# A change to a kernel

A Trainium2 kernel in raw Bass. Each change is traced through the code before it is run; then its result is given, and at the end why.

## The inputs

From the reference program:

~~~python
D_MODEL = 1024
BATCH = 1
SEQ = 512
DEPTH = 2
N_MEM = 256
EPS = 1e-6
D_MIX = D_MODEL
MLA_HEADS = 8
MLA_NOPE = 64
MLA_ROPE = 32
MLA_V = 64
Q_LORA = 256
KV_LORA = 128
ROPE_THETA = 10000.0
Q_BLOCK = 128
MLA_WIDTH = MLA_HEADS * MLA_V
SG_HEADS = 8
SG_WIDTH = D_MIX - MLA_WIDTH
SG_HEAD_DIM = SG_WIDTH // SG_HEADS
CHUNK = 128
MEM_HEADS = 4
MEM_HEAD_DIM = D_MODEL // MEM_HEADS
D_FF = 2816
CONV_W = 3
IN_COLS = Q_LORA + KV_LORA + MLA_ROPE + 2 * SG_WIDTH
kernel_name = "hybrid_mla_gmlp_memory_convffn_encoder"
_drawn_inputs = setup_inputs
def setup_inputs(seed: int = 0) -> dict:
    key = jax.random.key(seed)
    ks = jax.random.split(key, 32)
    def nrm(k, shape, scale):
        return jax.random.normal(k, shape, jnp.float32) * scale
    def gain(k, shape):
        return 1.0 + 0.02 * jax.random.normal(k, shape, jnp.float32)
    L = DEPTH
    x = nrm(ks[0], (BATCH, SEQ, D_MODEL), 1.0)
    mem = nrm(ks[1], (BATCH, N_MEM, D_MODEL), 1.0)
    positions = (jnp.arange(SEQ, dtype=jnp.int32)[None, :]
                 + jax.random.randint(ks[2], (BATCH, 1), 0, 4096, dtype=jnp.int32))
    return {
        "x": x,
        "mem": mem,
        "positions": positions,
        "norm_mix_g": gain(ks[3], (L, D_MODEL)),
        "w_in": nrm(ks[4], (L, D_MODEL, IN_COLS), D_MODEL ** -0.5),
        "q_norm_g": gain(ks[5], (L, Q_LORA)),
        "w_uq": nrm(ks[6], (L, Q_LORA, MLA_HEADS * (MLA_NOPE + MLA_ROPE)), Q_LORA ** -0.5),
        "kv_norm_g": gain(ks[7], (L, KV_LORA)),
        "w_ukv": nrm(ks[8], (L, KV_LORA, MLA_HEADS * (MLA_NOPE + MLA_V)), KV_LORA ** -0.5),
        "sg_ln_g": gain(ks[9], (L, SG_WIDTH)),
        "sg_ln_b": nrm(ks[10], (L, SG_WIDTH), 0.02),
        "sg_w_s": nrm(ks[11], (L, SG_HEADS, CHUNK, CHUNK), 0.5 * CHUNK ** -0.5),
        "sg_b_s": gain(ks[12], (L, SG_HEADS, CHUNK)),
        "out_norm_mla_g": gain(ks[13], (L, MLA_WIDTH)),
        "out_norm_sg_g": gain(ks[14], (L, SG_WIDTH)),
        "w_out": nrm(ks[15], (L, D_MIX, D_MODEL), D_MIX ** -0.5),
        "norm_mem_g": gain(ks[16], (L, D_MODEL)),
        "mem_norm_g": gain(ks[17], (L, D_MODEL)),
        "w_mq": nrm(ks[18], (L, D_MODEL, D_MODEL), D_MODEL ** -0.5),
        "w_mkv": nrm(ks[19], (L, D_MODEL, 2 * D_MODEL), D_MODEL ** -0.5),
        "w_mo": nrm(ks[20], (L, D_MODEL, D_MODEL), D_MODEL ** -0.5),
        "norm_ffn_g": gain(ks[21], (L, D_MODEL)),
        "w_up": nrm(ks[22], (L, D_MODEL, 2 * D_FF), D_MODEL ** -0.5),
        "conv_w": nrm(ks[23], (L, CONV_W, 2 * D_FF), CONV_W ** -0.5),
        "conv_b": nrm(ks[24], (L, 2 * D_FF), 0.02),
        "w_down": nrm(ks[25], (L, D_FF, D_MODEL), D_FF ** -0.5),
        "final_norm_g": gain(ks[26], (D_MODEL,)),
    }
def setup_inputs(seed=0):
    import zlib
    import numpy as np
    out = dict(_drawn_inputs(seed))
    spreads = {}
    factors = {'q_norm_g': 5.062,
     'sg_ln_g': 8.0,
     'sg_ln_b': 8.0,
     'sg_b_s': 4.974,
     'out_norm_mla_g': 3.748,
     'out_norm_sg_g': 3.893,
     'norm_mem_g': 8.0,
     'mem_norm_g': 8.0,
     'norm_ffn_g': 3.752,
     'conv_b': 3.656,
     'final_norm_g': 2.814}
    for name, (base, spread) in spreads.items():
        noise = np.random.default_rng([zlib.crc32(name.encode()), seed]).standard_normal(out[name].shape)
        drawn = base * np.exp(spread * noise) if base else spread * noise
        out[name] = __import__('jax').numpy.asarray(drawn.astype(out[name].dtype))
    for name, factor in factors.items():
        out[name] = (out[name] * factor).astype(out[name].dtype)
    return out
~~~

## The kernel

This version passes the check below. Parts that the changes do not touch are left out, as marked.

~~~python
import numpy as np
from contextlib import ExitStack
import concourse.bass as bass
from concourse import mybir
F32 = mybir.dt.float32
F32R = mybir.dt.float32r
I32 = mybir.dt.int32
ALU = mybir.AluOpType
ACT = mybir.ActivationFunctionType
AXX = mybir.AxisListType.X
P = 128
DEPTH, SEQ, D, N_MEM = 2, 512, 1024, 256
KD = D // P
TT = SEQ // P
EPS = 1e-6
HEADS, NOPE, ROPE, VD = 8, 64, 32, 64
QK = NOPE + ROPE
Q_LORA, KV_LORA = 256, 128
SG, SG_HEADS, SG_HD = 512, 8, 64
MEM_HEADS, MEM_HD = 4, 256
MT = N_MEM // P
D_FF = 2816
FT = D_FF // P
SCALE = float(QK) ** -0.5
MEM_SCALE = float(MEM_HD) ** -0.5
BLK = 1024
RAW, SPLIT = 4, 4
AHEAD = 3
B_LAT = 0
# ... lines 30 to 38 stand in the diff
B_MO = B_MQ + 8
B_UP = (B_MO + 8, B_MO + 8 + 24 + 12)
B_DN = (B_UP[0] + 24, B_UP[1] + 20)
GROUPS = (6, 5)
EARLY = 2
BLOCKS = B_DN[1] + 10
# ... lines 45 to 56 left out
G_MIX, G_Q, G_KV, G_MLA, G_SG, G_MTOK, G_MEM, G_FFN = 0, 8, 10, 11, 15, 19, 27, 35
# ... lines 58 to 60 left out
GAIN = (G_MIX, G_Q, G_KV, G_MLA, G_MTOK, G_MEM, G_FFN)
TWO_PI = 2 * np.pi
PI_A = 6.28125
PI_B = float(np.float32(np.round((TWO_PI - PI_A) * 2 ** 20) / 2 ** 20))
# ... lines 65 to 72 stand in the diff
        self.per_layer, self.start = per_layer, start
    def at(self, layer, n, later=0):
        return layer * self.per_layer + (n + self.start + later * self.per_layer)
def encoder_program(nc, blocks_d, xT_d, memT_d, pos_d, par_d, ln_d, fin_d, freq_d, out_d):
    with ExitStack() as ctx:
        def sb(name, shape, dt=F32):
            return ctx.enter_context(nc.sbuf_tensor(name, shape, dt))
        def sig(name, per_layer, start=0):
            return Signal(ctx, nc, name, per_layer, start)
        x = sb("x", [P, KD, SEQ])
        h_hi = sb("h_hi", [P, KD, SEQ], F32R)
        h_lo = sb("h_lo", [P, KD, SEQ], F32R)
# ... lines 85 to 88 left out
        work = sb("work", [P, 18, SEQ])
        trig = sb("trig", [P, 2, SEQ])
        par = sb("par", [P, NPAR])
        mix_g = sb("mix_g", [P, (DEPTH + 1) * KD])
# ... lines 93 to 101 left out
        cq_hi, cq_lo = arena[:, 24:26, :], arena[:, 26:28, :]
# ... lines 103 to 117 left out
        acc, sq, nv, r0, rs = work[:, 8, :], work[:, 9:11, :], work[:, 11, :], work[:, 12, :], work[:, 13, :]
# ... lines 119 to 121 left out
        rot = work[:, 11:14, :]
        vt = work[:, 14:18, :]
        acc_o, sq_o = work[:, 14, :], work[:, 15:17, :]
        conv = work[:, 0:8, :]
# ... lines 126 to 132 left out
        rsum = work[0:64, 11, :]
        hsum, hrec = small[:, 80:88], small[:, 88:96]
        ms, nms = small[:, 72:76], small[:, 76:80]
        ps = [ctx.enter_context(nc.psum_tensor(f"ps{i}", [P, SEQ], F32)) for i in range(8)]
        BM = (0, 1, 6, 7)
        BA, BB = (0, 1, 2, 3), (4, 5, 6, 7)
        raw_in = [sig(f"raw_in{i}", 16 * BLOCKS // RAW) for i in range(RAW)]
        hi_done = sig("hi_done", BLOCKS)
        lo_done = sig("lo_done", BLOCKS)
        used = sig("used", BLOCKS, SPLIT)
        x_in = [ctx.enter_context(nc.semaphore(f"x_in{i}")) for i in range(KD // 2)]
# ... lines 144 to 148 left out
        out_done = ctx.enter_context(nc.semaphore("out_done"))
# ... lines 150 to 154 left out
        sq_done = sig("sq_done", TILE0[-1])
# ... lines 156 to 160 left out
        y_done = sig("y_done", Y0[-1])
# ... lines 162 to 173 left out
        svh_done = sig("svh_done", 4)
        svl_done = sig("svl_done", 4)
        v_mm = sig("v_mm", TT - 1)
        mq_mm = sig("mq_mm", 6)
        wv_mm = sig("wv_mm", TT - 1)
        vh_done = sig("vh_done", 4)
        vl_done = sig("vl_done", 4)
# ... lines 181 to 192 stand in the diff
        mrecip_done = sig("mrecip_done", MEM_HEADS * TT)
        score_mm = sig("score_mm", HEADS * TT)
        nmax_done = sig("nmax_done", HEADS * TT)
# ... lines 196 to 200 left out
        rsum_done = sig("rsum_done", HEADS)
        hrec_done = sig("hrec_done", HEADS)
        spread = sig("spread", HEADS)
        o_done = sig("o_done", HEADS)
        mix_mm = sig("mix_mm", SG_HEADS // 2 - 1)
        gated = sig("gated", SG_HEADS)
# ... lines 207 to 237 left out
        def q_bank(h):
            return (4, 6)[h] if h < 2 else 4
# ... lines 240 to 243 left out
        def _(sp):
# ... lines 245 to 250 left out
            with sp.Fori(0, DEPTH * BLOCKS // RAW - 1) as i:
                for r in range(RAW):
                    sp.wait_ge(lo_done.sem, i * RAW + (r + 1))
# ... lines 254 to 256 left out
            for t in range(KD):
                sp.wait_ge(out_done, t + 1)
                sp.dma_start(out_d[:, t, :], conv[:, t, :]).then_inc(stored, 16)
            sp.wait_ge(stored, 16 * KD)
        @block.gpsimd
        def _(gp):
# ... lines 263 to 267 left out
            def layer(l):
                def need(s, n):
                    gp.wait_ge(s.sem, s.at(l, n))
# ... lines 271 to 275 left out
                def low(b, i=0, step=0):
                    gp.wait_ge(hi_done.sem, l * BLOCKS + i * step + (b + 1))
                    gp.tensor_tensor(w_lo[:, b % SPLIT, :], raw[:, b % RAW, :], w_hi[:, b % SPLIT, :].bitcast(F32),
                                     ALU.subtract).then_inc(lo_done.sem, 1)
                def lows(b0, n):
                    with gp.Fori(0, n // SPLIT) as i:
                        for r in range(SPLIT):
                            low(b0 + r, i, SPLIT)
# ... lines 284 to 290 stand in the diff
                        .then_inc(roped.sem, 1)
                def rotated_low(h):
                    need(peh_done, h + 1)
                    gp.tensor_tensor(q_lo[64:96, h % 2, :], rot[64:96, 2, :], q_hi[64:96, h % 2, :].bitcast(F32),
                                     ALU.subtract).then_inc(pel_done.sem, 1)
                def gate_low(t):
                    need(svh_done, t + 1)
                    gp.tensor_tensor(sv_lo[:, t, :], vt[:, t, :], sv_hi[:, t, :].bitcast(F32), ALU.subtract)\
                        .then_inc(svl_done.sem, 1)
                lows(0, B_V + AHEAD)
                need(lo_done, B_V + AHEAD)
                for h in range(2):
                    rotate(h)
                    rotated_low(h)
                need(pel_done, 2)
                for b in range(B_V + AHEAD, B_V + 7):
# ... lines 307 to 323 stand in the diff
        @block.scalar
        def _(act):
            act.sem_inc(used.sem, SPLIT)
            for n in range(DEPTH):
                act.dma_start(mix_g[:, KD * n:KD * n + KD], par_d[n, :, G_MIX:G_MIX + KD]).then_inc(gain_in[n > 0], 16)
                if n == 0:
                    act.dma_start(work[64:128, 2, :].bitcast(I32), pos_d.to_broadcast([2 * ROPE, SEQ]))\
                        .then_inc(const_in, 16)
                    act.dma_start(freq[:, :], freq_d).then_inc(const_in, 16)
            act.dma_start(mix_g[:, KD * DEPTH:KD * DEPTH + KD], fin_d).then_inc(gain_in[1], 16)
            def hi_and_square(l, m, t, x_tiles, later=0):
                act.wait_ge(x_ready.sem, x_ready.at(l, x_tiles))
                g = mix_g[:, bass.ds(l * KD + (later * KD + t), 1)] if m == MIX \
                    else par[:, GAIN[m] + t:GAIN[m] + t + 1]
                act.activation(h_hi[:, t, :], x[:, t, :], ACT.Copy, scale=g).then_inc(nhi_done.sem, 1)
                if t == 1 and m > 0:
                    act.wait_ge(nlo_done.sem, nlo_done.at(l, TILE0[m]))
                if t >= 3:
                    act.wait_ge(add_done.sem, add_done.at(l, ADD0[m] + t - 2, later))
                act.activation(acc if t == 0 else sq[:, (t - 1) % 2, :], x[:, t, :], ACT.Square)\
                    .then_inc(sq_done.sem, 1)
            act.wait_ge(gain_in[0], 16)
            for t in range(EARLY):
                hi_and_square(0, MIX, t, t + 1 - 8)
# ... lines 348 to 354 stand in the diff
                    act.wait_ge(s.sem, s.at(l, n))
                def split(b, i=0, step=0):
# ... lines 357 to 361 left out
                    act.activation(w_hi[:, b % SPLIT, :], raw[:, r, :], ACT.Copy).then_inc(hi_done.sem, 1)
                def ahead(b, i=0, step=0):
                    if b + AHEAD < BLOCKS:
                        split(b + AHEAD, i, step)
# ... lines 366 to 377 left out
                def root(m, v=nv):
# ... lines 379 to 383 left out
                    act.activation(r0[:, 0:n], r0[:, 0:n], ACT.Exp, scale=-0.5).then_inc(r0_done.sem, 1)
                def his(m, dst, blocks={}):
                    n = NORM_COLS[m]
                    for t in range(NORM_TILES[m]):
# ... lines 388 to 390 left out
                        act.activation(dst(t), sq[:, t % 2, 0:n], ACT.Copy,
                                       scale=par[:, GAIN[m] + t:GAIN[m] + t + 1]).then_inc(nhi_done.sem, 1)
                def small_root(i):
# ... lines 394 to 397 left out
                    act.activation(sm_r, sm_r, ACT.Exp, scale=-0.5).then_inc(s_r0.sem, 1)
# ... lines 399 to 410 left out
                for j in range(2):
                    act.activation(cq_hi[:, j, :], ps[4 + j][:, :], ACT.Copy, scale=par[:, G_Q + j:G_Q + j + 1])\
                        .then_inc(nhi_done.sem, 1)
                    act.activation((acc, sq[:, 0, :])[j], ps[4 + j][:, :], ACT.Square).then_inc(sq_done.sem, 1)
# ... lines 415 to 417 left out
                for p in range(2):
                    act.activation(k_hi[64:96, p, :], rot[64:96, 2, :], ACT.Copy).then_inc(kpe_hi.sem, 1)
# ... lines 420 to 423 left out
                ahead(B_U + 2)
# ... lines 425 to 427 left out
                ahead(B_U + 3)
                ahead(B_WV)
                for t in range(TT):
                    if t < TT - 1:
                        need(wv_mm, t + 1)
                    else:
                        block_used(B_WV)
                    act.activation(v_hi[:, t, :], ps[BB[t]][:, :], ACT.Copy).then_inc(vh_done.sem, 1)
                for t in range(TT):
                    act.activation(u[:, t, :], ps[BA[t]][:, :], ACT.Gelu_apprx_tanh, scale=rs_tok[:, t:t + 1])\
                        .then_inc(u_done.sem, 1)
                ahead(B_HEAD[0])
                def q_part(h):
                    need(qp_mm, h + 1)
# ... lines 442 to 448 stand in the diff
                    else:
                        block_used(B_HEAD[h // 2])
                    act.activation(k_hi[0:64, h % 2, :], ps[k_bank(h)][0:64, :], ACT.Copy).then_inc(kh_done.sem, 1)
                def rotated(h):
                    need(roped, h + 1)
                    act.activation(q_hi[64:96, h % 2, :], rot[64:96, 2, :], ACT.Copy).then_inc(peh_done.sem, 1)
                def exps(i):
# ... lines 456 to 458 left out
                    act.activation(e[:, i % 3, :], ps[6 + i % 2][:, :], ACT.Exp, bias=nmx[:, i % 4:i % 4 + 1],
                                   scale=qs[:, i % TT:i % TT + 1], accum_out=hsum[:, i % 8:i % 8 + 1]).then_inc(exp_done.sem, 1)
                def turned_hi(i):
                    need(turned, i + 1)
                    h, t = divmod(i, TT)
                    if t == 0 and h >= 2:
                        need(pv_mm, h - 1)
# ... lines 466 to 473 stand in the diff
                        .then_inc(sq_done.sem, 1)
                def gate_turned(f):
                    need(sg_turned, f + 1)
                    act.activation(h_hi[:, 4 + f, :], ps[2][:, :], ACT.Copy,
                                   scale=par[:, G_SG + f:G_SG + f + 1]).then_inc(sgh_done.sem, 1)
                for h in range(2):
                    q_part(h)
                    k_part(h)
                    if h == 1:
                        ahead(B_V)
                    rotated(h)
                act.preload_act_table_set("natural_log_exp_and_others")
                exps(0)
                exps(1)
                for b in range(B_V + 1, B_V + 4):
                    ahead(b)
                for t in range(TT):
                    if t < TT - 1:
                        need(v_mm, t + 1)
                    else:
                        block_used(B_V + 3)
                    act.activation(vt[:, t, :], ps[BA[t]][:, :], ACT.Gelu_apprx_tanh, scale=rs_tok[:, t:t + 1])\
                        .then_inc(vg_done.sem, 1)
# ... lines 497 to 506 stand in the diff
                        if h == 0:
                            ahead(B_HEAD[1])
# ... lines 509 to 522 stand in the diff
                        if h == 0:
                            small_root(2)
                        if h == 6:
# ... lines 526 to 537 stand in the diff
                root(MLA)
                his(MLA, lambda t: h_hi[:, t, :], {2: B_OUT + 1})
                ahead(B_OUT + 2)
                squares(MTOK, lambda t: memT[:, t, :], lambda t: need(mem_in, 16) if t == 0 else None)
                ahead(B_OUT + 3)
                ahead(B_OUT + 4)
                root(MTOK)
                his(MTOK, lambda t: mt_hi[:, t, :], {2: B_OUT + 5, 5: B_OUT + 6})
                ahead(B_OUT + 7)
                def keys(g):
                    block_used(B_MK + 4 * g + 3)
                    for j in range(4):
                        act.activation(km_hi[:, 4 * g + j, :], ps[(BB, BA)[g][j]][:, 0:N_MEM], ACT.Copy)\
                            .then_inc(kmh_done.sem, 1)
                def values(g):
                    block_used(B_MV + 4 * g + 3)
                    for j in range(MT):
                        act.activation(vm_hi[:, 2 * j + g, :], ps[4 + 2 * g + j][:, :], ACT.Copy)\
# ... lines 556 to 581 left out
                def mexps(i):
# ... lines 583 to 585 left out
                    act.activation(em[:, i % 4, :], ps[BM[i % 4]][:, 0:N_MEM], ACT.Exp, bias=nmx[:, i % 4:i % 4 + 1],
                                   scale=ms[:, i % TT:i % TT + 1], accum_out=sums[:, i % 4:i % 4 + 1])\
# ... lines 588 to 592 left out
                def mturned_hi(i):
                    need(mturned, i + 1)
                    h, t = divmod(i, TT)
                    if t == 0 and h >= 2:
                        need(mpv_mm, 2 * h - 2)
                    act.activation(pm_hi[h % 2][:, :, P * t:P * t + P],
                                   ps[2 + i % 2][:, 0:MT * P].rearrange("p (k q) -> p k q", k=MT), ACT.Copy)\
                        .then_inc(pmh_done.sem, 1)
                def outputs(h):
                    for j in range(2):
                        need(mpv_mm, 2 * h + j + 1)
                        act.activation(qm_hi[:, 2 * h + j, :], ps[4 + j][:, :], ACT.Copy)\
                            .then_inc(omh_done.sem, 1)
                act.preload_act_table_set("natural_log_exp_and_others")
                for i in range(3):
                    mexps(i)
# ... lines 609 to 618 stand in the diff
                outputs(MEM_HEADS - 1)
                for b in range(B_MO, B_MO + 5):
                    ahead(b)
                for t in range(4):
                    hi_and_square(l, FFN, t, 8 + t + 1)
                for b in range(B_MO + 5, B_MO + 8):
                    ahead(b)
                for t in range(4, KD):
                    hi_and_square(l, FFN, t, 8 + t + 1)
                def up_group(half, r, i, step):
                    g = sum(GROUPS[:half]) + r
                    for b in range(B_UP[half] + 4 * r, B_UP[half] + 4 * r + 4):
                        ahead(b, i, 4 * step)
# ... lines 632 to 634 left out
                    for j in range(2):
                        for s in range(2):
# ... lines 637 to 640 left out
                            act.activation(conv[:, bank + 2 * j + s, :], lin[:, 2 * j + s, :], ACT.Identity,
                                           bias=cb, scale=cw).then_inc(tap1.sem, 1)
# ... lines 643 to 646 left out
                    for j in range(2):
# ... lines 648 to 650 left out
                        act.activation(dst, conv[:, bank + 2 * j:bank + 2 * j + 1, :], ACT.Copy).then_inc(fh_done.sem, 1)
                for half in range(2):
# ... lines 653 to 662 left out
                    for b in range(B_DN[half], B_DN[half] + 2 * GROUPS[half]):
                        ahead(b)
# ... lines 665 to 667 left out
            with act.Fori(0, DEPTH) as l:
                layer(l)
            for t in range(EARLY, KD):
                act.wait_ge(x_ready.sem, x_ready.at(DEPTH, t + 1 - 8))
                if t >= 3:
                    act.wait_ge(add_done.sem, add_done.at(DEPTH, t - 2))
                act.activation(sq[:, (t - 1) % 2, :], x[:, t, :], ACT.Square).then_inc(sq_done.sem, 1)
            act.preload_act_table_set("natural_log_exp_and_others")
            act.wait_ge(nv_done.sem, nv_done.at(DEPTH, 1))
# ... lines 677 to 686 stand in the diff
            pos, ang, kt, red = work[64:128, 3, :], work[64:128, 4, :], work[64:128, 5, :], work[64:128, 0, :]
            steps = [0]
            def prep(ins):
# ... lines 690 to 712 left out
            dve.wait_ge(gain_in[1], 16 * DEPTH)
            dve.sem_inc(scaled.sem, scaled.start)
            def low_and_add(l, m, t, later=0):
                dve.wait_ge(nhi_done.sem, nhi_done.at(l, TILE0[m] + t + 1, later))
# ... lines 717 to 720 left out
                if t >= 1:
                    dve.wait_ge(sq_done.sem, sq_done.at(l, TILE0[m] + t + 1, later))
                    if t >= 2:
                        dve.wait_ge(add_done.sem, add_done.at(l, ADD0[m] + t - 1, later))
                    dve.tensor_tensor(acc, acc, sq[:, (t - 1) % 2, :], ALU.add).then_inc(add_done.sem, 1)
# ... lines 726 to 729 left out
            def adds(l, m, first=1):
                n = NORM_COLS[m]
                for t in range(first, NORM_TILES[m]):
                    dve.wait_ge(sq_done.sem, sq_done.at(l, TILE0[m] + t + 1))
                    if t >= 2:
                        dve.wait_ge(add_done.sem, add_done.at(l, ADD0[m] + t - 1))
                    dve.tensor_tensor(acc[:, 0:n], acc[:, 0:n], sq[:, (t - 1) % 2, 0:n], ALU.add)\
                        .then_inc(add_done.sem, 1)
            def layer_tools(l):
                count = [0]
                def need(s, n):
                    dve.wait_ge(s.sem, s.at(l, n))
                def link(ins):
                    count[0] += 1
                    ins.then_inc(dve_step.sem, 1)
                    dve.wait_ge(dve_step.sem, dve_step.at(l, count[0]))
# ... lines 746 to 757 left out
                def apply(m, src, hi, lo):
                    n = NORM_COLS[m]
                    def y(t):
                        if t >= 2:
                            need(nlo_done, TILE0[m] + t - 1)
                        dve.tensor_tensor(sq[:, t % 2, 0:n], src(t), rs[:, 0:n], ALU.mult).then_inc(y_done.sem, 1)
# ... lines 764 to 777 left out
            half_turn = [(i + 16) % 32 for i in range(32)]
            def layer(l):
# ... lines 780 to 790 left out
                dve.tensor_tensor(lat_kv, ps[6][:, :], rs, ALU.mult).then_inc(lat_done.sem, 1)
                dve.tensor_tensor(key, ps[7][64:96, :], rs[64:96, :], ALU.mult).then_inc(lat_done.sem, 1)
# ... lines 793 to 812 left out
                for p in range(2):
                    need(kpe_hi, p + 1)
                    link(dve.tensor_tensor(k_lo[64:96, p, :], rot[64:96, 2, :], k_hi[64:96, p, :].bitcast(F32),
# ... lines 816 to 821 left out
                for t in range(TT):
                    need(vh_done, t + 1)
                    dve.tensor_tensor(v_lo[:, t, :],
                                      ps[BB[t]][:, :], v_hi[:, t, :].bitcast(F32), ALU.subtract)\
# ... lines 826 to 835 stand in the diff
                                      ALU.subtract).then_inc(kl_done.sem, 1)
                def maximum(i, mm, done, scores, minus_scale):
                    c = slice(i % 4, i % 4 + 1)
# ... lines 839 to 842 left out
                def recip(i, exps, done):
                    c = slice(i % 4, i % 4 + 1)
# ... lines 845 to 847 left out
                    maximum(i, score_mm, nmax_done, ps[6 + i % 2][:, :], nqs)
                def recip_sums(h):
                    need(exp_done, TT * h + TT)
# ... lines 851 to 860 stand in the diff
                    need(sq_done, TILE0[MLA] + t + 1)
                    if t >= 2:
                        need(add_done, ADD0[MLA] + t - 1)
                    dve.tensor_tensor(acc_o, acc_o, sq_o[:, (t - 1) % 2, :], ALU.add).then_inc(add_done.sem, 1)
                def turned_lo(i):
                    need(pth_done, i + 1)
                    h, t = divmod(i, TT)
                    c = slice(P * t, P * t + P)
                    dve.tensor_tensor(pt_lo[h % 2][:, :, c], ps[i % 2][:, :].rearrange("p (k q) -> p k q", k=TT),
                                      pt_hi[h % 2][:, :, c].bitcast(F32), ALU.subtract).then_inc(ptl_done.sem, 1)
                def statistics(src, t):
                    link(dve.bn_stats(bn[:, t, :], src[:, t, :]))
                    dve.sem_inc(dve_passed, 1)
                    link(dve.bn_aggr(mv[:, t, :], bn[:, t, :]))
                def gated_heads(n):
                    for s in range(2 * n, 2 * n + 2):
                        if n < SG_HEADS // 2 - 1:
                            need(mix_mm, n + 1)
                        else:
                            need(used, B_WS + 1)
                        us = u[:, :, SG_HD * s:SG_HD * s + SG_HD]
                        dve.scalar_tensor_tensor(out=us, in0=ps[2][:, (s % 2) * 256:(s % 2) * 256 + 256]
                                                 .rearrange("p (c d) -> p c d", c=TT),
                                                 scalar=par[:, C_BS + s:C_BS + s + 1], in1=us,
                                                 op0=ALU.add, op1=ALU.mult).then_inc(gated.sem, 1)
# ... lines 886 to 892 left out
                    k_part(h)
                amax(0)
# ... lines 895 to 904 stand in the diff
                        q_part(h + 2)
                    if t == 3 and h >= 1:
# ... lines 907 to 909 left out
                    if h == 0 and t in (1, 2):
                        need(vg_done, 4)
                        statistics(vt, 2 * t - 2)
                        statistics(vt, 2 * t - 1)
                        if t == 2:
# ... lines 915 to 922 stand in the diff
                                               ALU.subtract, ALU.mult))
                        link(dve.tensor_tensor(vt[:, g, :], vt[:, g, :], ln_gb[:, 0, :], ALU.mult))
                        dve.tensor_tensor(vt[:, g, :], vt[:, g, :], ln_gb[:, 1, :], ALU.add).then_inc(vn_done.sem, 1)
                    if (h, t) in GATE_STEPS:
# ... lines 927 to 936 stand in the diff
                    if h == 7 and t == 0:
                        small_root(3)
# ... lines 939 to 944 left out
                turned_lo(HEADS * TT - 1)
# ... lines 946 to 988 left out
                def mmax(i):
                    maximum(i, mscore_mm, mnmax_done, ps[BM[i % 4]][:, 0:N_MEM], nms)
                def mturned_lo(i):
                    need(pmh_done, i + 1)
                    h, t = divmod(i, TT)
                    c = slice(P * t, P * t + P)
# ... lines 995 to 1001 left out
                for i in range(3):
                    mmax(i)
# ... lines 1004 to 1015 stand in the diff
                outputs(MEM_HEADS - 1)
                for g in range(2):
# ... lines 1018 to 1022 left out
                def up_group(half, r, i, step):
# ... lines 1024 to 1027 left out
                    def scale(j, s):
                        dve.tensor_tensor(lin[:, 2 * j + s, :], ps[bank + 2 * s + j][:, :], rs, ALU.mult)\
                            .then_inc(scaled.sem, 1)
                    def outer(j, s):
# ... lines 1032 to 1034 left out
                        at = s * FT + 2 * g + j
# ... lines 1036 to 1040 left out
                    def product(j):
# ... lines 1042 to 1045 left out
                        dve.tensor_tensor(c, c, conv[:, bank + 2 * j + 1, :], ALU.mult).then_inc(prod_done.sem, 1)
                    def low(j):
                        dve.wait_ge(fh_done.sem, l * FT + i * (2 * step) + (2 * g + j + 1))
                        at = bass.ds(i * (2 * step) + (2 * r + j), 1) if step else slice(2 * r + j, 2 * r + j + 1)
                        dve.tensor_tensor(hid_lo[:, at, :], conv[:, bank + 2 * j:bank + 2 * j + 1, :],
                                          hid_hi[:, at, :].bitcast(F32), ALU.subtract).then_inc(fl_done.sem, 1)
# ... lines 1052 to 1078 left out
            with dve.Fori(0, DEPTH) as l:
                layer(l)
            need, link, mean_square, newton, apply, small_root, count = layer_tools(DEPTH)
            adds(DEPTH, MIX, EARLY)
# ... lines 1083 to 1091 stand in the diff
            def layer(l):
                def need(s, n):
                    pe.wait_ge(s.sem, s.at(l, n))
                def block_ready(b, i=0, step=0):
                    pe.wait_ge(lo_done.sem, l * BLOCKS + i * step + (b + 1))
                def product3(out, a_hi, a_lo, b_hi, b_lo, first, last):
                    pe.matmul(out, a_hi, b_hi, start=first, stop=False)
                    pe.matmul(out, a_hi, b_lo, start=False, stop=False)
                    return pe.matmul(out, a_lo, b_hi, start=False, stop=last)
# ... lines 1101 to 1108 left out
                def token_sums(m, bank):
                    need(add_done, ADD0[m + 1])
                    for t in range(TT):
                        last = pe.matmul(ps[bank][:, t:t + 1], acc[:, P * t:P * t + P], ones[:, 0:1], start=True, stop=True)
                    last.then_inc(ssq_tok.sem, 1)
# ... lines 1114 to 1120 left out
                def project(b0, banks, x_hi, x_lo, ready, n=SEQ, cols=None, blocks=4, i=0, step=0,
                            between=None, norm_after=None, order=None, tile_mm=None):
                    order = order or list(range(blocks))
                    for n_kp, kp in enumerate(order):
                        block_ready(b0 + n_kp, i, step)
                        wh, wl = halves(b0 + n_kp, 512)
# ... lines 1127 to 1129 left out
                        for jk, j in turns(len(banks), final):
# ... lines 1131 to 1134 left out
                            last = product3(ps[banks[j]][0:c.stop - c.start, 0:n], wh[:, jk, c], wl[:, jk, c],
                                            x_hi[:, k, 0:n], x_lo[:, k, 0:n],
                                            n_kp == 0 and jk == 0, final and jk == 1)
                            if tile_mm and final and jk == 1 and j < len(banks) - 1:
                                last.then_inc(tile_mm.sem, 1)
                        last.then_inc(used.sem, 1)
                def project_tokens(b0, banks, x_hi, x_lo, ready, between=None, tile_mm=None):
                    for kp in range(4):
# ... lines 1143 to 1145 left out
                        wh, wl = halves(b0 + kp, 512)
                        for jk, j in turns(len(banks), kp == 3):
# ... lines 1148 to 1151 left out
                            last = product3(ps[banks[j]][:, :], x_hi[:, k, c], x_lo[:, k, c],
                                            wh[:, jk, :], wl[:, jk, :], k == 0, k == 7)
                            if tile_mm and k == 7 and j < len(banks) - 1:
                                last.then_inc(tile_mm.sem, 1)
                        last.then_inc(used.sem, 1)
# ... lines 1157 to 1172 left out
                block_ready(B_WV)
                wh, wl = halves(B_WV, 512)
                need(nlo_done, TILE0[NKV] + 1)
                for t in range(TT):
                    c = slice(P * t, P * t + P)
                    last = product3(ps[BB[t]][:, :], ckv_hi[:, 0, c], ckv_lo[:, 0, c], wh[:, 0, :], wl[:, 0, :],
                                    True, True)
                    if t < TT - 1:
                        last.then_inc(wv_mm.sem, 1)
                last.then_inc(used.sem, 1)
                def q_proj(h):
                    b = B_HEAD[h // 2]
                    if h % 2 == 0:
                        block_ready(b)
                    wh, wl = halves(b, BLK)
                    if h >= 2:
                        need(kl_done, h)
# ... lines 1190 to 1203 stand in the diff
                        need(vl_done, 2 * h + 2)
                    product3(ps[k_bank(h)][0:NOPE, :], wh[:, 0, c], wl[:, 0, c], ckv_hi[:, 0, :], ckv_lo[:, 0, :],
                             True, True).then_inc((used if h % 2 else kp_mm).sem, 1)
                def scores(i):
# ... lines 1208 to 1215 left out
                    c = slice(P * t, P * t + P)
                    product3(ps[6 + i % 2][:, :], q_hi[0:QK, h % 2, c], q_lo[0:QK, h % 2, c],
                             k_hi[0:QK, h % 2, :], k_lo[0:QK, h % 2, :], True, True).then_inc(score_mm.sem, 1)
                def turn(i):
# ... lines 1220 to 1222 left out
                    for k in range(TT):
                        last = pe.transpose(ps[i % 2][:, P * k:P * k + P], e[:, i % 3, P * k:P * k + P], ident[:, :])
                    last.then_inc(turned.sem, 1)
                def attend(h):
# ... lines 1227 to 1230 left out
                    for k in range(TT):
                        last = product3(ps[5][0:VD, :], v_hi[:, k, c], v_lo[:, k, c],
                                        pt_hi[h % 2][:, k, :], pt_lo[h % 2][:, k, :], k == 0, k == TT - 1)
                    last.then_inc(pv_mm.sem, 1)
                def spread_sums(h):
# ... lines 1236 to 1238 left out
                    for t in range(TT):
                        c = 4 * (h % 2) + t
                        last = pe.transpose(ps[3][:, P * t:P * t + P], hrec[:, c:c + 1].to_broadcast([P, P]), ident[:, :])
                    last.then_inc(spread.sem, 1)
                def mix(n):
# ... lines 1244 to 1248 left out
                    wh, wl = halves(B_WS, P)
                    for s in range(2 * n, 2 * n + 2):
                        c = slice(SG_HD * s, SG_HD * s + SG_HD)
                        out = ps[2][:, (s % 2) * 256:(s % 2) * 256 + 256].rearrange("p (c d) -> p c d", c=TT)
                        last = product3(out, wh[:, s, :], wl[:, s, :], sv_hi[:, :, c], sv_lo[:, :, c], True, True)
                    last.then_inc((mix_mm if n < SG_HEADS // 2 - 1 else used).sem, 1)
                def turn_gated(f):
# ... lines 1256 to 1259 left out
                    for t in range(TT):
                        last = pe.transpose(ps[2][:, P * t:P * t + P], u[:, t, P * f:P * f + P], ident[:, :])
                    last.then_inc(sg_turned.sem, 1)
# ... lines 1263 to 1316 left out
                def mscores(i):
# ... lines 1318 to 1321 left out
                    for k in range(2):
                        f = 2 * h + k
                        last = product3(ps[BM[i % 4]][:, 0:N_MEM], qm_hi[:, f, c], qm_lo[:, f, c],
                                        km_hi[:, f, :], km_lo[:, f, :], k == 0, k == 1)
                    last.then_inc(mscore_mm.sem, 1)
                def mturn(i):
# ... lines 1328 to 1330 left out
                    for k in range(MT):
                        last = pe.transpose(ps[2 + i % 2][:, P * k:P * k + P], em[:, i % 4, P * k:P * k + P], ident[:, :])
                    last.then_inc(mturned.sem, 1)
                def mattend(h):
# ... lines 1335 to 1337 left out
                    for j in range(2):
                        f = 2 * h + j
                        c = slice((f % 4) * P, (f % 4) * P + P)
                        for k in range(MT):
                            at = 2 * k + f // 4
                            last = product3(ps[4 + j][:, :], vm_hi[:, at, c], vm_lo[:, at, c],
                                            pm_hi[h % 2][:, k, :], pm_lo[h % 2][:, k, :], k == 0, k == MT - 1)
                        last.then_inc(mpv_mm.sem, 1)
# ... lines 1346 to 1390 left out
            with pe.Fori(0, DEPTH) as l:
                layer(l)
            pe.wait_ge(add_done.sem, add_done.at(DEPTH, KD - 1))
            pe.matmul(ps[4][:, :], ones[:, :], acc, start=True, stop=True).then_inc(ssq_done.sem, 1)
def _pack(w, c0, width):
    k = w.shape[0] // (2 * P)
    return w[:, c0:c0 + width].reshape(k, 2, P, width).transpose(0, 2, 1, 3).reshape(k, P, 2 * width)
def _weight_blocks(w_in, w_uq, w_ukv, w_s, w_out, w_mkv, w_mq, w_mo, w_up, w_down):
    out = np.zeros((BLOCKS, P, BLK), np.float32)
    c3 = Q_LORA + KV_LORA + ROPE
    for k in range(2):
        out[B_LAT:B_LAT + 4, :, 512 * k:512 * k + c3] = \
            w_in[:, 0:c3].reshape(4, 2, P, c3)[:, k]
    out[B_U:B_U + 4] = _pack(w_in, c3, SG)
    out[B_V:B_V + 4] = _pack(w_in, c3 + SG, SG)
# ... lines 1406 to 1415 stand in the diff
            out[base + 4 * g:base + 4 * g + 4] = _pack(w, c + 512 * g, 512)
    for g in range(2):
        out[B_OUT + 4 * g:B_OUT + 4 * g + 4] = _pack(w_out, 512 * g, 512)[[2, 3, 0, 1]]
    g = 0
    for half in range(2):
# ... lines 1421 to 1429 left out
def _columns(v):
    return v.reshape(-1, P).T
# ... lines 1432 to 1443 left out
    half = ROPE // 2
# ... lines 1445 to 1467 left out
~~~

## The check

Each version is built for the chip and then run in the instruction-level simulator with its race detector on. The run must end, and the outputs must be finite and agree with the reference within bounds. A version can fail by a data race, a semaphore race, a deadlock, NaN or inf, wrong values, a read of memory that it has not written, or a refusal by the build. The simulator fills memory that was never written with NaN and refuses most reads of bytes that still belong to an earlier tile. The race detector takes semaphore waits and drains, with what follows from them, as order. Queue order serves between TensorE's matmuls and transposes, except in the row-tile case below; on another engine it does not order a compute instruction's write after an earlier compute instruction's read, whatever the distance. It also counts as data races, when nothing orders them, two engines on one PSUM bank and 32-partition quadrant, reads included; two matmuls from different row tiles of one tiling mode into one bank and quadrant; and two Pool instructions in which different Q7 cores both read or both write the same 16 partitions, the cores being counted from each operand's start partition. A wait on an engine's compute instruction covers its earlier compute instructions. Most reads of SBUF or PSUM bytes last written under another tensor's name are refused, padding included.

## Change 1, to the kernel above

~~~diff
--- before.py
+++ after.py
@@ -30,9 +30,9 @@
 B_U = B_LAT + 4
 B_WV = B_U + 4
 B_V = B_WV + 2
-B_HEAD = (B_WV + 1, B_V + 4, B_V + 5, B_V + 6)
-B_WS = B_V + 7
-B_OUT = B_WS + 1
+B_HEAD = (B_WV + 1, B_V + 4, B_V + 5, B_V + 7)
+B_WS = B_V + 6
+B_OUT = B_V + 8
 B_MK = B_OUT + 8
 B_MV = B_MK + 8
 B_MQ = B_MV + 8
@@ -65,8 +65,10 @@
 PI_C = float(np.float32(TWO_PI - PI_A - PI_B))
 ROUND = 1.5 * 2.0 ** 23
 PI_IN = 3.1415925
-MIX_STEPS = ((4, 0), (4, 3), (5, 2), (6, 0))
-GATE_STEPS = ((4, 1), (5, 0), (5, 3), (6, 1))
+MIX_STEPS = ((4, 0), (4, 2), (5, 0), (5, 2))
+GATE_STEPS = ((4, 1), (4, 3), (5, 1), (5, 3))
+NORM_STEPS = ((1, 0), (1, 3), (2, 2), (3, 1))
+SPLIT_STEPS = ((1, 1), (2, 0), (2, 3), (3, 2))
 class Signal:
     def __init__(self, ctx, nc, name, per_layer, start=0):
         self.sem = ctx.enter_context(nc.semaphore(name))
@@ -181,12 +183,11 @@
         qp_mm = sig("qp_mm", HEADS)
         kp_mm = sig("kp_mm", HEADS // 2)
         qh_done = sig("qh_done", HEADS)
-        pe_copied = sig("pe_copied", HEADS)
+        pe_copied = sig("pe_copied", 2 * HEADS)
         ql_done = sig("ql_done", HEADS)
         roped = sig("roped", HEADS)
         kh_done = sig("kh_done", HEADS)
         kl_done = sig("kl_done", HEADS)
-        shuffled = sig("shuffled", HEADS)
         peh_done = sig("peh_done", HEADS)
         pel_done = sig("pel_done", HEADS)
         pool_step = sig("pool_step", 2 * HEADS)
@@ -284,7 +285,7 @@
                     for r in range(n // SPLIT * SPLIT, n):
                         low(b0 + r)
                 def rotate(h):
-                    need(shuffled, h + 1)
+                    need(pe_copied, 2 * h + 2)
                     link(gp.tensor_tensor(rot[64:96, 1, :], rot[64:96, 1, :], trig[64:96, 1, :], ALU.mult))
                     link(gp.tensor_tensor(rot[64:96, 2, :], rot[64:96, 0, :], trig[64:96, 0, :], ALU.mult))
                     gp.tensor_tensor(rot[64:96, 2, :], rot[64:96, 2, :], rot[64:96, 1, :], ALU.add)\
@@ -307,17 +308,17 @@
                     low(b)
                 for h in range(HEADS):
                     if h % 2 == 1:
-                        low(B_WS + h // 2)
+                        low(B_V + 7 + h // 2)
                     if h + 2 < HEADS:
-                        need(lo_done, B_WS + (h + 1) // 2)
-                        if h in (2, 3):
-                            need(svl_done, 2 * h - 2)
+                        need(lo_done, B_V + 7 + (h + 1) // 2)
+                        if h in (3, 4):
+                            need(svl_done, 2 * h - 4)
                         rotate(h + 2)
                         rotated_low(h + 2)
                         need(pel_done, h + 3)
-                    if h in (1, 2):
-                        gate_low(2 * h - 2)
-                        gate_low(2 * h - 1)
+                    if h in (2, 3):
+                        gate_low(2 * h - 4)
+                        gate_low(2 * h - 3)
                 lows(B_OUT + 3, BLOCKS - (B_OUT + 3))
             with gp.Fori(0, DEPTH) as l:
                 layer(l)
@@ -348,7 +349,6 @@
             act.wait_ge(trig_dve, 1)
             act.activation(trig[64:96, 1, :], work[64:96, 0, :], ACT.Sin).then_inc(trig_act, 1)
             act.activation(trig[64:96, 0, :], work[96:128, 0, :], ACT.Sin).then_inc(trig_act, 1)
-            act.preload_act_table_set("natural_log_exp_and_others")
             act.wait_ge(gain_in[1], 16 * DEPTH)
             def layer(l):
                 def need(s, n):
@@ -442,7 +442,9 @@
                     act.activation(q_hi[0:64, h % 2, :], ps[q_bank(h)][0:64, :], ACT.Copy).then_inc(qh_done.sem, 1)
                     if h > 0:
                         need(pel_done, h)
-                    act.activation(rot[64:96, 0, :], ps[q_bank(h)][64:96, :], ACT.Copy).then_inc(pe_copied.sem, 1)
+                    for k in range(2):
+                        act.activation(rot[64:96, k, :], ps[q_bank(h)][64 + 32 * k:96 + 32 * k, :], ACT.Copy)\
+                            .then_inc(pe_copied.sem, 1)
                 def k_part(h):
                     if h % 2 == 0:
                         need(kp_mm, h // 2 + 1)
@@ -466,8 +468,15 @@
                     act.activation(pt_hi[h % 2][:, :, P * t:P * t + P],
                                    ps[i % 2][:, :].rearrange("p (k q) -> p k q", k=TT), ACT.Copy)\
                         .then_inc(pth_done.sem, 1)
+                def copy_sums(h):
+                    need(spread, h + 1)
+                    if h > 0:
+                        need(o_done, h)
+                    act.activation(rsum, ps[3][0:64, :], ACT.Copy).then_inc(rsum_done.sem, 1)
                 def square_output(t):
                     need(o_done, 2 * t + 2)
+                    if t == 0:
+                        need(svl_done, 4)
                     if t == 3:
                         need(add_done, ADD0[MLA] + 1)
                     act.activation(acc_o if t == 0 else sq_o[:, (t - 1) % 2, :], o_mla[:, t, :], ACT.Square)\
@@ -497,10 +506,10 @@
                 act.preload_act_table_set("natural_log_exp_and_others")
                 for i in range(HEADS * TT):
                     h, t = divmod(i, TT)
+                    if i >= 1:
+                        turned_hi(i - 1)
                     if i + 2 < HEADS * TT:
                         exps(i + 2)
-                    if i >= 1:
-                        turned_hi(i - 1)
                     if t == 0:
                         if 1 <= h and h + 1 < HEADS:
                             rotated(h + 1)
@@ -509,14 +518,14 @@
                     if t == 1:
                         if h + 2 < HEADS:
                             q_part(h + 2)
-                        if h in (2, 4):
-                            ahead(B_HEAD[h // 2 + 1])
-                        if h == 6:
-                            ahead(B_WS)
+                        if h in (2, 4, 6):
+                            ahead(B_V + 4 + h // 2)
                         if h == 7:
                             ahead(B_OUT)
-                    if t == 1 and h in (3, 5, 7):
-                        square_output(h // 2 - 1)
+                    if t == 1 and h in (4, 5, 7):
+                        square_output({4: 0, 5: 1, 7: 2}[h])
+                    if t == 2 and h >= 1:
+                        copy_sums(h - 1)
                     if t == 3:
                         if h + 2 < HEADS:
                             k_part(h + 2)
@@ -526,12 +535,13 @@
                             small_root(3)
                     if h == 7 and t >= 2:
                         gate_turned(t - 2)
-                    if h in (1, 2) and t in (1, 3):
-                        g = 2 * h - 2 + t // 2
+                    if (h, t) in SPLIT_STEPS:
+                        g = SPLIT_STEPS.index((h, t))
                         need(vn_done, g + 1)
                         act.activation(sv_hi[:, g, :], vt[:, g, :], ACT.Copy).then_inc(svh_done.sem, 1)
                 turned_hi(HEADS * TT - 1)
                 gate_turned(2)
+                copy_sums(HEADS - 1)
                 gate_turned(3)
                 act.dma_start(memT, memT_d).then_inc(mem_in.sem, 16)
                 square_output(3)
@@ -609,10 +619,10 @@
                 for i in range(MEM_HEADS * TT):
                     h, t = divmod(i, TT)
                     mprobs(i)
+                    if i >= 1:
+                        mturned_hi(i - 1)
                     if i + 3 < MEM_HEADS * TT:
                         mexps(i + 3)
-                    if i >= 1:
-                        mturned_hi(i - 1)
                     if t == 1 and h >= 1:
                         outputs(h - 1)
                 mturned_hi(MEM_HEADS * TT - 1)
@@ -677,10 +687,6 @@
             act.activation(r0, nv, ACT.Ln).then_inc(ln_done.sem, 1)
             act.wait_ge(ln_done.sem, ln_done.at(DEPTH, 1))
             act.activation(r0, r0, ACT.Exp, scale=-0.5).then_inc(r0_done.sem, 1)
-            for t in range(KD):
-                act.wait_ge(y_done.sem, y_done.at(DEPTH, t + 1))
-                act.activation(conv[:, t, :], sq[:, t % 2, :], ACT.Copy, scale=mix_g[:, DEPTH * KD + t:DEPTH * KD + t + 1])\
-                    .then_inc(out_done, 1)
         @block.vector
         def _(dve):
             pos_i = work[64:128, 2, :].bitcast(I32)
@@ -826,10 +832,9 @@
                         .then_inc(vl_done.sem, 1)
                 def q_part(h):
                     need(qh_done, h + 1)
-                    need(pe_copied, h + 1)
+                    need(pe_copied, 2 * h + 2)
                     dve.tensor_tensor(q_lo[0:64, h % 2, :], ps[q_bank(h)][0:64, :], q_hi[0:64, h % 2, :].bitcast(F32),
                                       ALU.subtract).then_inc(ql_done.sem, 1)
-                    dve.stream_shuffle(rot[64:96, 1, :], rot[64:96, 0, :], half_turn).then_inc(shuffled.sem, 1)
                 def k_part(h):
                     need(kh_done, h + 1)
                     dve.tensor_tensor(k_lo[0:64, h % 2, :], ps[k_bank(h)][0:64, :], k_hi[0:64, h % 2, :].bitcast(F32),
@@ -851,10 +856,8 @@
                     c = slice(4 * (h % 2), 4 * (h % 2) + 4)
                     dve.reciprocal(hrec[:, c], hsum[:, c]).then_inc(hrec_done.sem, 1)
                 def attended(h):
-                    need(spread, h + 1)
+                    need(rsum_done, h + 1)
                     need(pv_mm, h + 1)
-                    dve.tensor_copy(rsum, ps[3][0:64, :]).then_inc(rsum_done.sem, 1)
-                    need(rsum_done, h + 1)
                     dve.tensor_tensor(o_mla[64 * (h % 2):64 * (h % 2) + 64, h // 2, :], ps[5][0:64, :], rsum, ALU.mult)\
                         .then_inc(o_done.sem, 1)
                 def add_square(t):
@@ -895,10 +898,10 @@
                 amax(1)
                 for i in range(HEADS * TT):
                     h, t = divmod(i, TT)
+                    if i >= 1:
+                        turned_lo(i - 1)
                     if i + 2 < HEADS * TT:
                         amax(i + 2)
-                    if i >= 1:
-                        turned_lo(i - 1)
                     if t == 0 and 1 <= h and h + 1 < HEADS:
                         k_part(h + 1)
                     if t == 2 and h + 2 < HEADS:
@@ -915,8 +918,8 @@
                             dve.tensor_scalar(sm_v, mv[:, :, 1], EPS, None, ALU.add).then_inc(s_v.sem, 1)
                     if h == 1 and t == 0:
                         small_root(2)
-                    if h in (1, 2) and t in (0, 2):
-                        g = 2 * h - 2 + t // 2
+                    if (h, t) in NORM_STEPS:
+                        g = NORM_STEPS.index((h, t))
                         if g == 0:
                             need(ln_in, 16)
                         link(dve.tensor_scalar(vt[:, g, :], vt[:, g, :], mv[:, g, 0:1], sm_t[:, g:g + 1],
@@ -927,10 +930,11 @@
                         gated_heads(GATE_STEPS.index((h, t)))
                     if t == 0 and h >= 1:
                         recip_sums(h - 1)
-                    if h == 6 and t == 2:
-                        need(gated, SG_HEADS)
-                        for c in range(TT):
-                            statistics(u, c)
+                    if h == 6:
+                        if t == 0:
+                            need(gated, SG_HEADS)
+                        statistics(u, t)
+                    if h == 6 and t == 3:
                         link(dve.tensor_tensor(sm_t, mv[:, :, 0], mv[:, :, 0], ALU.mult))
                         dve.scalar_tensor_tensor(out=sm_v, in0=sm_t, scalar=EPS, in1=mv[:, :, 1], op0=ALU.add,
                                                  op1=ALU.add).then_inc(s_v.sem, 1)
@@ -1004,12 +1008,12 @@
                 recip(0, mexp_done, mrecip_done)
                 for i in range(MEM_HEADS * TT):
                     h, t = divmod(i, TT)
-                    if i + 3 < MEM_HEADS * TT:
-                        mmax(i + 3)
                     if i + 1 < MEM_HEADS * TT:
                         recip(i + 1, mexp_done, mrecip_done)
                     if i >= 1:
                         mturned_lo(i - 1)
+                    if i + 3 < MEM_HEADS * TT:
+                        mmax(i + 3)
                     if t == 2 and h >= 1:
                         outputs(h - 1)
                 mturned_lo(MEM_HEADS * TT - 1)
@@ -1083,9 +1087,8 @@
             mean_square(MIX, 4)
             newton(MIX)
             for t in range(KD):
-                if t >= 2:
-                    dve.wait_ge(out_done, t - 1)
-                dve.tensor_tensor(sq[:, t % 2, :], x[:, t, :], rs, ALU.mult).then_inc(y_done.sem, 1)
+                dve.scalar_tensor_tensor(out=conv[:, t, :], in0=x[:, t, :], scalar=mix_g[:, DEPTH * KD + t:DEPTH * KD + t + 1],
+                                         in1=rs, op0=ALU.mult, op1=ALU.mult).then_inc(out_done, 1)
         @block.tensor
         def _(pe):
             pe.wait_ge(const_done, 3)
@@ -1190,14 +1193,14 @@
                     else:
                         need(vl_done, 2 * h + 1)
                     for k in range(2):
-                        c = slice(k * 2 * QK + (h % 2) * QK, k * 2 * QK + (h % 2) * QK + QK)
-                        last = product3(ps[q_bank(h)][0:QK, :], wh[:, 0, c], wl[:, 0, c], cq_hi[:, k, :], cq_lo[:, k, :],
+                        c = slice((2 * k + h % 2) * P, (2 * k + h % 2) * P + P)
+                        last = product3(ps[q_bank(h)][:, :], wh[:, 0, c], wl[:, 0, c], cq_hi[:, k, :], cq_lo[:, k, :],
                                         k == 0, k == 1)
                     last.then_inc(qp_mm.sem, 1)
                 def k_proj(h):
                     b = B_HEAD[h // 2]
                     wh, wl = halves(b, BLK)
-                    c = slice(4 * QK + (h % 2) * NOPE, 4 * QK + (h % 2) * NOPE + NOPE)
+                    c = slice(4 * P + (h % 2) * NOPE, 4 * P + (h % 2) * NOPE + NOPE)
                     if h >= 2:
                         need(ql_done, h + 1)
                     else:
@@ -1406,10 +1409,15 @@
     ukv = w_ukv.reshape(KV_LORA, HEADS, NOPE + VD)
     out[B_WV, :, 0:HEADS * VD] = ukv[:, :, NOPE:].reshape(KV_LORA, HEADS * VD)
     uq = w_uq.reshape(2, P, HEADS, QK)
+    half = ROPE // 2
     for p in range(HEADS // 2):
         for k in range(2):
-            out[B_HEAD[p], :, 2 * QK * k:2 * QK * (k + 1)] = uq[k, :, 2 * p:2 * p + 2, :].reshape(P, 2 * QK)
-        out[B_HEAD[p], :, 4 * QK:4 * QK + 2 * NOPE] = ukv[:, 2 * p:2 * p + 2, 0:NOPE].reshape(P, 2 * NOPE)
+            for i in range(2):
+                c = (2 * k + i) * P
+                out[B_HEAD[p], :, c:c + QK] = uq[k, :, 2 * p + i]
+                out[B_HEAD[p], :, c + QK:c + QK + half] = uq[k, :, 2 * p + i, NOPE + half:]
+                out[B_HEAD[p], :, c + QK + half:c + P] = uq[k, :, 2 * p + i, NOPE:NOPE + half]
+        out[B_HEAD[p], :, 4 * P:4 * P + 2 * NOPE] = ukv[:, 2 * p:2 * p + 2, 0:NOPE].reshape(P, 2 * NOPE)
     out[B_WS] = w_s.transpose(2, 0, 1).reshape(P, SG_HEADS * P)
     for base, w, c in ((B_MK, w_mkv, 0), (B_MV, w_mkv, D), (B_MQ, w_mq, 0), (B_MO, w_mo, 0)):
         for g in range(2):
~~~

### Trace

1. The hunks in order.
   - Block indices: `B_HEAD` becomes (9, 14, 15, 17), `B_WS` 16, `B_OUT` stays 18.
   - Step tables for mix, gate, norm and split.
   - Semaphores: `pe_copied` doubles, `shuffled` goes.
   - Pool: the `rotate` wait, `low` indices, and `gate_low` at h = 2, 3.
   - ACT: one table preload goes. `q_part` copies two PSUM quadrants. `copy_sums` is new, `square_output(0)` moves, `turned_hi` precedes `exps`, `mturned_hi` precedes `mexps`, and the last output loop goes.
   - DVE: the shuffle and the `rsum` copy go, steps are reordered, statistics are spread over h = 6, and the final output goes straight to `conv`.
   - PE: the q head projections are 128 rows wide.
   - Host packing follows.

2. Do the block numbers still meet? Pool runs `low` on 13..16, then `B_V + 7 + h // 2` gives 17, 18, 19, 20 for h = 1, 3, 5, 7, and `lows` starts at 21. ACT's `ahead(B_V + 4 + h // 2)` gives 15, 16, 17, hence splits 18, 19, 20; `ahead(B_OUT)` gives 21. No index is skipped. Slot reuse: split 20 overwrites slot 0 (block 16), which mix(3) frees at (5,2), and it runs at (6,1). Split 21 reuses block 17, freed by `k_proj(7)` in head 5.

3. Does `used` count in block order? `gated_heads(3)` takes `used` at 17, which must mean mix(3). `k_proj(7)` gives count 18 only if issued after mix(3) at (5,2). The PE step loop is left out. The printed facts are that ACT takes `k_part(7)` at (5,3), and `k_proj(7)` needs `ql_done` 8, made by DVE at (5,2). That fits mix first but does not prove it.

4. Packing. For i, k the columns start at (2k+i)·128: 96 original, then rope 16..31, then rope 0..15, ending at +128. `q_proj` slices `(2 * k + h % 2) * P`, width 128. The key part is at 512..639, below 1024. Row 96+j holds rope element (j+16)%32, exactly `half_turn`. The values match.

5. Wider q output. Bank 4 or 6 is now written on all 128 partitions. For h = 0, 1 the wait on `vl_done` 1 and 3 covers the full-height reads of BB[0] = 4 and BB[2] = 6. Later, `kl_done` ≥ h guards `q_proj`. DVE reads 0:64 only after `pe_copied` 2h+2, and `k_proj` waits `ql_done` h+1, so ACT's reads of both upper quadrants are finished. A 96:128 source to a 64:96 destination is the shift the trig activations already make.

6. Who owns `rot[64:96, 1]`? ACT writes it (work 12, formerly r0). For h = 0 ACT has waited `qp_mm` 1, behind `vl_done` 1, behind DVE's key work. For h > 0 `pel_done` h covers Pool's in-place multiply and reads. Pool waits `pe_copied` 2h+2, covering both copies. RAW and WAR are ordered.

7. Pool core conflicts. `rotate` runs on 64:96 and `gate_low` on 128 partitions, so cores differ and waits are needed. Gates 0, 1 follow `pel_done` 5; h = 3 waits `svl_done` 2. Gates 2, 3 follow `pel_done` 6; h = 4 waits `svl_done` 4. At h = 5 `low(19)` is covered by `lo_done` 20.

8. Can mix(0) at (4,0) block the chain? It needs all four `svl_done`. Pool's gates 2, 3 follow `rotated_low(5)`, which needs `peh_done` 6 from ACT `rotated(5)` at (4,0), after `turned_hi(15)` and `exps(18)`. Those need turn(15), scores(18) and amax(18). A cycle arises only if PE issues mix(0) before scores(18) or turn(15); those lines are left out, and nothing printed puts it there.

9. `vt` against `acc_o` and `sq_o` (work 14..16). `square_output(0)` at (4,1) waits `svl_done` 4, so DVE, ACT and Pool have all finished with `vt`. The others at (5,1) and (7,1) are where they were. Norm (1,0), (1,3), (2,2), (3,1) feed splits (1,1), (2,0), (2,3), (3,2), each producer first. `mv` and `sm_t` are rewritten only from (6,0) and (6,3).

10. `copy_sums`. ACT writes `rsum` (work 11, partitions 0:64), disjoint from `rot` on 64:96. It waits `spread` h+1 and, for h > 0, `o_done` h, so DVE's last read is done. DVE waits `rsum_done`, whose count per head is unchanged. For head h−1, ACT runs at (h,2) and DVE attends at (h,3). To reach a spread even at (h,3), PE needs exp up to i and `pth_done` of i−1, both issued on ACT before this copy. At the tail ACT does `gate_turned(2)`, `copy_sums(7)`, `gate_turned(3)`. If DVE's low for gate 1 came after `attended(7)` a cycle would close; that order is left out.

11. Swapped loops. `turned_hi(i-1)` needs turn(i−1), fed by `exps(i-1)` issued at step i−3. By the swap, `amax(i+2)` waits in addition only for `turned_lo(i-1)`. `exps` of head h+1 begins at (h,2), behind an amax later than `recip_sums(h-1)` at (h,0), so `hsum` is safe. In the memory loop, `mprobs(i)` uses `recip(i)` from DVE step i−1; `recip(i+1)` uses `mexps(i+1)` from ACT step i−2; `mturned_lo(i-1)` follows ACT step i before its `mexps`. No cycle.

12. Mix and gates. mix(1) at (4,2) waits for gate 0 at (4,1), mix(3) at (5,2) for gate 2 at (5,1), and each gate follows its mix by a step. Statistics at (6,0) wait `gated` 8. The link total stays eight.

13. Final output. DVE reads `mix_g` after waiting `gain_in[1]` = 32, which both DMAs supply. `rs` comes from newton as before, and x·g·rs is the same product. Earlier `conv` readers ended before `ssq_done`. `out_done` has one incrementer. The removed preload changes no arithmetic, and the later preloads stay.

14. Weighing. Every printed hazard closes. The riskiest new access is ACT's write of `rsum`, closed by `need(o_done, h)` and `need(rsum_done, h + 1)`. What remains rests on unprinted PE and tail order (steps 3, 8, 10), where the printed placements are consistent. The forecast is a pass.

Verdict before the run: it passes the check (chance of passing: 79 in 100).

### Result

The version passed the check.

## Why change 1 passed

A near version failed with a data race:

~~~text
RaceCondition: Single-core race (core 0)
WRITE(work) without proper synchronization with prior op READ(work) which is Pool instruction #50, but this WRITE is only synchronized with Pool instructions through #49.
Prior Instruction I-279 :  PL TensorTensor wait:S[svh_done]>=R[Pool_tmp_276] out=[dt.float32r@h_lo_set+2048:[[4096, 128], [1, 512]]] in=[dt.float32@work_set+7168:[[9216, 128], [1, 512]], dt.float32@h_hi_set+2048:[[4096, 128], [1, 512]]] op=AluOpType.subtract  update:S[svl_done]++1
[cut]
~~~

From that version to this one:

~~~diff
--- before.py
+++ after.py
@@ -476,4 +476,6 @@
                 def square_output(t):
                     need(o_done, 2 * t + 2)
+                    if t == 0:
+                        need(svl_done, 4)
                     if t == 3:
                         need(add_done, ADD0[MLA] + 1)
@@ -521,6 +523,6 @@
                         if h == 7:
                             ahead(B_OUT)
-                    if t == 1 and h in (3, 5, 7):
-                        square_output(h // 2 - 1)
+                    if t == 1 and h in (4, 5, 7):
+                        square_output({4: 0, 5: 1, 7: 2}[h])
                     if t == 2 and h >= 1:
                         copy_sums(h - 1)
~~~

The tight spot is tile 14 of `work`, which is both `vt[:, 0, :]` and `acc_o`. Pool's `gate_low(0)` reads it, and ACT's `square_output(0)` overwrites it.

Before the change, `gate_low(0)` ran at h = 1. ACT's write at (3,1) followed `q_part(5)`, whose `need(pel_done, h)` asks for 5, and `rotated_low(4)` came after that gate. The change moves `gate_low(0)` to h = 2, behind `need(pel_done, h + 3)`, so `pel_done` 5 no longer reaches it.

The near version kept the write at (3,1) with no added wait. Its message prints Pool #50 reading `work_set+7168`. Since 7168 / 512 = 14, and the output is `h_lo_set+2048` with `svl_done` as update, this is the first gate. The writer is cut off: likely ACT's square into `acc_o`. Being ordered "through #49" fits `pel_done` 5 from `rotated_low(4)`.

Here `need(svl_done, 4)` orders all four Pool reads before the square. The write also moves to (4,1). That is needed for the wait, because ACT issues the fourth split only at (3,2), so waiting at (3,1) would block ACT on itself (not run). At (4,1) `q_part(6)` also waits for `pel_done` 6, which covers `gate_low(0)`; which line alone suffices is not run.

The rule is the check's: a write needs waits after an earlier read on another engine.

On a chip. No chip run of this version is shown, and a pass in the simulator leaves that open.

The trace in hindsight. The forecast was right. Step 9 decided it: it names the overlap of `vt` with `acc_o` and closes it with `svl_done` 4. Step 14 ranks the `rsum` write as riskiest, while the near version failed at the step 9 place. Step 3 (order of mix(3) and `k_proj(7)`), step 8 (where PE issues mix(0)), step 10 (PE's waits before the spread, DVE's `attended` step, the tail order) and step 12 (mix's wait on gates) rested on left-out lines. So did step 13's claim about earlier `conv` readers. The pass settles these for the simulator: no deadlock, race or wrong value came from them.

To carry over. When a read of a shared buffer is moved later on one engine, recheck whether the wait that used to cover it before another engine's overwrite still does, and that any new wait stands after the waiting engine's own part in producing that signal.
